# A change to a kernel

A Trainium2 kernel in raw Bass. Each change is traced through the code before it is run; then its result is given, and at the end why.

## The inputs

From the reference program:

~~~python
D_MODEL = 1024
BATCH = 1
SEQ = 1024
DEPTH = 2
N_MIXERS = 2
N_SWA_LAYERS = (DEPTH + 1) // 2
N_DIFF_LAYERS = DEPTH // 2
HEAD_DIM = 64
QBLK = 128
SWA_HEADS = D_MODEL // HEAD_DIM
SWA_KV_HEADS = SWA_HEADS // 4
SWA_GROUP = SWA_HEADS // SWA_KV_HEADS
WINDOW = 128
KBLK = QBLK + 2 * WINDOW
SWA_QKV_WIDTH = (SWA_HEADS + 2 * SWA_KV_HEADS) * HEAD_DIM
DIFF_HEADS = D_MODEL // (2 * HEAD_DIM)
DIFF_VDIM = 2 * HEAD_DIM
DIFF_QKV_WIDTH = 2 * DIFF_HEADS * HEAD_DIM * 2 + DIFF_HEADS * DIFF_VDIM
N_GROUPS = 4
EXPERTS_PER_GROUP = 8
N_EXPERTS = N_GROUPS * EXPERTS_PER_GROUP
TOP_K = 2
D_EXPERT = D_MODEL // 2
MOE_BLK = 128
NORM_EPS = 1e-6
SUBLN_EPS = 1e-5
kernel_name = "hybrid_swa_diffattn_hmoe_encoder"
_drawn_inputs = setup_inputs
def setup_inputs(seed: int = 0) -> dict:
    key = jax.random.key(seed)
    ks = jax.random.split(key, 20)
    f32 = jnp.float32
    nrm = lambda k, shape, scale: jax.random.normal(k, shape, f32) * scale
    return {
        "x": jax.random.normal(ks[0], (BATCH, SEQ, D_MODEL), f32),
        "norm_mix": 1.0 + nrm(ks[1], (DEPTH, D_MODEL), 0.02),
        "norm_ffn": 1.0 + nrm(ks[2], (DEPTH, D_MODEL), 0.02),
        "swa_w_qkv": nrm(ks[3], (N_SWA_LAYERS, D_MODEL, SWA_QKV_WIDTH), D_MODEL ** -0.5),
        "swa_w_o": nrm(ks[4], (N_SWA_LAYERS, SWA_HEADS * HEAD_DIM, D_MODEL), (SWA_HEADS * HEAD_DIM) ** -0.5),
        "swa_sink": nrm(ks[5], (N_SWA_LAYERS, SWA_HEADS), 0.5),
        "diff_w_qkv": nrm(ks[6], (N_DIFF_LAYERS, D_MODEL, DIFF_QKV_WIDTH), D_MODEL ** -0.5),
        "diff_w_o": nrm(ks[7], (N_DIFF_LAYERS, DIFF_HEADS * DIFF_VDIM, D_MODEL), (DIFF_HEADS * DIFF_VDIM) ** -0.5),
        "diff_lambda": nrm(ks[8], (N_DIFF_LAYERS, 4, HEAD_DIM), 0.1),
        "diff_subln": 1.0 + nrm(ks[9], (N_DIFF_LAYERS, DIFF_VDIM), 0.02),
        "moe_w_group": nrm(ks[10], (DEPTH, D_MODEL, N_GROUPS), D_MODEL ** -0.5),
        "moe_b_group": nrm(ks[11], (DEPTH, N_GROUPS), 0.01),
        "moe_w_router": nrm(ks[12], (DEPTH, D_MODEL, N_EXPERTS), D_MODEL ** -0.5),
        "moe_b_router": nrm(ks[13], (DEPTH, N_EXPERTS), 0.01),
        "moe_w_gate": nrm(ks[14], (DEPTH, N_EXPERTS, D_MODEL, D_EXPERT), D_MODEL ** -0.5),
        "moe_w_up": nrm(ks[15], (DEPTH, N_EXPERTS, D_MODEL, D_EXPERT), D_MODEL ** -0.5),
        "moe_w_down": nrm(ks[16], (DEPTH, N_EXPERTS, D_EXPERT, D_MODEL), D_EXPERT ** -0.5),
        "final_norm": 1.0 + nrm(ks[17], (D_MODEL,), 0.02),
    }
def setup_inputs(seed=0):
    import zlib
    import numpy as np
    out = dict(_drawn_inputs(seed))
    spreads = {}
    factors = {}
    for name, (base, spread) in spreads.items():
        noise = np.random.default_rng([zlib.crc32(name.encode()), seed]).standard_normal(out[name].shape)
        drawn = base * np.exp(spread * noise) if base else spread * noise
        out[name] = jnp.asarray(drawn.astype(out[name].dtype))
    for name, factor in factors.items():
        out[name] = (out[name] * factor).astype(out[name].dtype)
    return out
~~~

## The kernel

This version passes the check below. Parts that the changes do not touch are left out, as marked.

~~~python
import math
from contextlib import ExitStack
import concourse.bass as bass
from concourse import mybir
F32 = mybir.dt.float32
F32R = mybir.dt.float32r
I32 = mybir.dt.int32
ALU = mybir.AluOpType
ACT = mybir.ActivationFunctionType
AX = mybir.AxisListType.X
P = 128
T = 1024
D = 1024
NT = T // P
KD = D // P
HALF = 512
HEAD = 64
Q_SCALE = HEAD ** -0.5
NORM_EPS = 1e-6
SUBLN_EPS = 1e-5
MASKED = -1e30
HALVES = (slice(0, 64), slice(64, 128))
GROUPS = 4
PER_GROUP = 8
EXPERTS = GROUPS * PER_GROUP
HIDDEN = 512
KH = HIDDEN // P
TOP_K = 2
CAP = 96
SPARE = T * TOP_K // CAP
ROWS = EXPERTS + SPARE
COLS = ROWS + 2
STEPS = T // CAP
PIECE = KD * HIDDEN // 2
EARLY = 4
class Step:
    def __init__(self, eng, sem, base=0):
        self.eng, self.sem, self.base, self.n = eng, sem, base, 0
    def __call__(self, instruction):
        self.n += 1
        instruction.then_inc(self.sem, 1)
        self.eng.wait_ge(self.sem, self.base + self.n)
def wait_count(eng, sem, count):
    if not (isinstance(count, int) and count == 0):
        eng.wait_ge(sem, count)
def wait_apart(eng, sem, count, passed):
    eng.wait_ge(sem, count)
    eng.sem_inc(passed, 1)
class Trunk:
    def __init__(self, nc, stack):
        self.nc, self.stack, self.used = nc, stack, []
    def sem(self, name):
        handle = self.nc.alloc_semaphore(name=name)
        self.used.append(handle)
        return handle
    def lasting_sem(self, name):
        return self.nc.alloc_semaphore(name=name)
    def clear_semaphores(self):
        numbers = sorted(h.num for h in self.used)
        spans = []
        for n in numbers:
            if spans and spans[-1][1] == n:
# ... lines 63 to 69 stand in the diff
                    pool.sem_clear(range(a, b))
        for h in self.used:
            self.nc.release_semaphore(h)
        self.used = []
def setup(t):
    nc = t.nc
    keep = t.stack.enter_context
    t.x = keep(nc.sbuf_tensor("x_res", [P, NT, D], F32))
    t.ident = keep(nc.sbuf_tensor("ident", [P, P], F32))
    t.zero_col = keep(nc.sbuf_tensor("zero_col", [P, 1], F32))
    t.eps_col = keep(nc.sbuf_tensor("eps_col", [P, 1], F32))
    t.weight = keep(nc.sbuf_tensor("choice_weight", [P, 2, NT], F32))
    t.router = Router(t, keep)
    t.out_slot = keep(nc.sbuf_tensor("choice_slot", [P, 2 * NT], I32))
    t.shared = keep(nc.sbuf_tensor("shared", [P, 3 * 4 * 3 * P], F32))
    t.first_back = [t.shared[:, i * D:(i + 1) * D] for i in range(EARLY)]
    t.first_gathered = [t.lasting_sem(f"first_back_{i}") for i in range(EARLY)]
    t.first_count = [0] * EARLY
    made = t.sem("const_made")
    with nc.Block() as block:
        @block.gpsimd
        def _(pool):
            pool.memset(t.ident[:, :], 0.0).then_inc(made, 1)
            pool.memset(t.zero_col[:, :], 0.0)
            pool.memset(t.eps_col[:, :], NORM_EPS)
            pool.wait_ge(made, 1)
            pool.affine_select(out=t.ident[:, :], in_=t.ident[:, :], compare_op=ALU.not_equal, fill=1.0,
                               base=0, pattern=[[-1, P]], channel_multiplier=1).then_inc(made, 1)
class Router:
    def __init__(self, t, keep):
        sb = lambda what, *shape: keep(t.nc.sbuf_tensor(f"router_{what}", [P, *shape], F32))
        self.w, self.b, self.gain = sb("w", KD, GROUPS + EXPERTS), sb("b", GROUPS + EXPERTS), sb("gain", KD)
        self.loaded = t.lasting_sem("router_loaded")
    def load(self, sp, args, i):
        cut = GROUPS
        by_block = lambda a: a.rearrange("(k p) n -> p k n", p=P)
        sp.dma_start(self.w[:, :, 0:cut], by_block(args["moe_w_group"][i])).then_inc(self.loaded, 16)
        sp.dma_start(self.w[:, :, cut:], by_block(args["moe_w_router"][i])).then_inc(self.loaded, 16)
        sp.dma_start(self.b[:, 0:cut], args["moe_b_group"][i].unsqueeze(0).broadcast_to((P, GROUPS))).then_inc(self.loaded, 16)
        sp.dma_start(self.b[:, cut:], args["moe_b_router"][i].unsqueeze(0).broadcast_to((P, EXPERTS))).then_inc(self.loaded, 16)
        sp.dma_start(self.gain[:, :], args["norm_ffn"][i].rearrange("(k p) -> p k", p=P),
                     allow_slow_non_contiguous=True).then_inc(self.loaded, 16)
class Resident:
    def complete(self, eng, tt):
        pass
    def add(self, dve, tt):
        pass
class Loaded(Resident):
    def __init__(self, t, x_rows):
        self.t, self.x_rows = t, x_rows
        self.loaded = [t.sem(f"x_loaded_{i}") for i in range(NT // 2)]
    def load(self, sp):
        for i, loaded in enumerate(self.loaded):
            sp.dma_start(self.t.x[:, 2 * i:2 * i + 2, :], self.x_rows[2 * i * P:2 * (i + 1) * P, :]
                         .rearrange("(a p) n -> p a n", p=P)).then_inc(loaded, 16)
    def complete(self, eng, tt):
        eng.wait_ge(self.loaded[tt // 2], 16)
def gather_back(t, pool, m, into, landed):
    tt, c = divmod(m, 2)
    pool.indirect_dma_start(out=into, out_offset=None, in_=t.dram[1],
                            in_offset=bass.IndirectOffsetOnAxis(t.out_slot[:, c * NT + tt:c * NT + tt + 1], 0)).then_inc(landed, 16)
class Combined:
    def __init__(self, t, name, more=()):
        self.t, self.buffers = t, t.first_back + list(more)
        self.gathered = t.first_gathered + [t.sem(f"{name}_back_{i}") for i in range(len(more))]
        self.base = list(t.first_count) + [0] * len(more)
        for i in range(EARLY):
            t.first_count[i] += 2 * NT // len(self.buffers)
        self.added = t.sem(f"{name}_added")
    def gather(self, pool):
        bufs = len(self.buffers)
        for m in range(EARLY, 2 * NT):
            if m >= bufs:
                pool.wait_ge(self.added, m - bufs + 1)
            gather_back(self.t, pool, m, self.buffers[m % bufs], self.gathered[m % bufs])
    def add(self, dve, tt):
        bufs = len(self.buffers)
        for c in range(TOP_K):
            m = 2 * tt + c
# ... lines 149 to 176 left out
        at = tt % self.tiles_T
# ... lines 178 to 274 left out
        at = 0
# ... lines 276 to 366 left out
def windowed_attention(t, gain, w_qkv, w_o, sink, x_rows, args):
# ... lines 368 to 374 left out
    before = [sum(tiles[:i]) for i in range(NT)]
    TILES = sum(tiles)
    with ExitStack() as ctx:
# ... lines 378 to 409 left out
        v_turned, v_rows_ready = t.sem("a0_v_turned"), t.sem("a0_v_rows_ready")
# ... lines 411 to 416 left out
        with nc.Block() as block:
            @block.sync
# ... lines 419 to 431 left out
            @block.gpsimd
# ... lines 433 to 438 left out
            @block.scalar
# ... lines 440 to 491 left out
            @block.vector
            def _(dve):
# ... lines 494 to 514 left out
                def group(g, last_group):
                    own = Step(dve, dve_own, OWN * g)
                    own(dve.tensor_copy(sink4[:, :], sinks[:, bass.ds(g * QH, QH)]))
                    def value_rows(b):
# ... lines 519 to 522 left out
                        last.then_inc(v_rows_ready, 1)
# ... lines 524 to 598 left out
            @block.tensor
            def _(pe):
                def group(g, first_group):
# ... lines 602 to 607 left out
                    def head_scores(i):
                        n = 8 * g + i
                        a, b = blocks[i]
                        if i == 0:
                            pe.wait_ge(parts_ready, 6 * g + 4)
                        if i == 3:
                            pe.wait_ge(parts_ready, 6 * g + 6)
                        for h in range(QH):
                            if i >= 1:
                                pe.wait_ge(biased, 4 * (n - 1) + h + 1)
                            for k_part in (k_hi, k_lo):
                                last = pe.matmul(S[:, h, 0:tiles[i] * P], q_parts[:, h, i * P:(i + 1) * P],
                                                 k_part[:, a * P:(b + 1) * P], start=(k_part is k_hi), stop=(k_part is k_lo))
                            last.then_inc(scores, 1)
# ... lines 622 to 647 left out
                    for o in range(6):
# ... lines 649 to 652 left out
                        if o == 4:
                            head_scores(0)
                            value_rows(0)
                    head_scores(1)
                    value_rows(1)
                    for i in range(NT):
                        if i + 2 < NT:
                            head_scores(i + 2)
                        if i == 0:
                            pe.wait_ge(v_rows_ready, 2 * g + 2)
                        product(i)
                group(0, True)
                with pe.Fori(1, KV) as g:
                    group(g, False)
                for tt in range(NT):
                    out_proj.tensor(pe, tt)
def route(t, name, gain, layer, moe):
    nc = t.nc
    NL = GROUPS + EXPERTS
    PAD = EXPERTS // 2
    PARTS = ((0, NT // 2), (NT // 2, NT))
    with ExitStack() as ctx:
        sb = lambda *a: ctx.enter_context(nc.sbuf_tensor(*a))
        ps = lambda *a: ctx.enter_context(nc.psum_tensor(*a))
        turn_banks = ps(f"{name}_T", [P, 4, HALF], F32)
        L_ps = ps(f"{name}_L", [P, 2, HALF], F32)
        turned = lambda tt: turn_banks[:, 2 * (tt % 2):2 * (tt % 2) + 2, :].rearrange("p b (k n) -> p (b k) n", k=4)
        R_ps = ps(f"{name}_R", [P, HALF], F32)
        C_ps = ps(f"{name}_C", [P, HALF], F32)
        table_ps, owner_ps = L_ps[0:CAP, 0, 0:2 * COLS], L_ps[0:1, 1, 0:P]
        BUFS, router = 4, t.router
        gain_b = sb(f"{name}_gain", [P, D], F32)
        junk = sb(f"{name}_junk", [P, D], F32)
        hn = sb(f"{name}_rows", [P, BUFS, D], F32)
        xT = sb(f"{name}_xT", [P, 2, KD, P], F32)
        ssq, rms, rstd = (sb(f"{name}_{what}", [P, NT], F32) for what in ("ssq", "rms", "rstd"))
        w_sb = sb(f"{name}_w", [P, KD, NL], F32)
        lT = moe.xg[0:NL, 0:T]
        lg = sb(f"{name}_lg", [P, NT, NL], F32)
        below = sb(f"{name}_below", [P, P], F32)
        ones = sb(f"{name}_ones", [P, P], F32)
        below_r, ones_r = sb(f"{name}_below_r", [P, P], F32R), sb(f"{name}_ones_r", [P, P], F32R)
        count_i = sb(f"{name}_count_i", [P, CAP], I32)
        count_up = sb(f"{name}_count_up", [P, CAP], F32)
        count_dn = sb(f"{name}_count_dn", [P, CAP], F32)
        at_i, tile_i = sb(f"{name}_at_i", [P, 1], I32), sb(f"{name}_tile_i", [P, 2, NT], I32)
        at = sb(f"{name}_at", [P, 1], F32)
        tile = sb(f"{name}_tile", [P, 2 * NT], F32)
        in_lo = lambda a, n: moe.lo[1][:, a:a + 2 * NT * n].rearrange("p (c n) -> p c n", n=n)
        place_hot, token_hot = in_lo(0, CAP), in_lo(2 * NT * CAP, 2 * COLS)
        row_hot = junk[:, 0:2 * NT * COLS].rearrange("p (c n) -> p c n", n=COLS)
        listed = sb(f"{name}_listed", [CAP, COLS], F32)
        v = lambda what, *shape: sb(f"{name}_{what}", [P, *shape], F32)
        gm, gh, gs = v("gm", NT), v("gh", NT, GROUPS), v("gs", NT, GROUPS)
        gd, gsum, pg = v("gd", NT, GROUPS), v("gsum", NT), v("pg", NT)
        le = v("le", NT, EXPERTS)
        top = v("top", 2, NT)
        seen = v("seen", NT, EXPERTS)
        code = v("code", 2, NT)
        hot = v("hot", 2, NT * EXPERTS)
        hots = sb(f"{name}_hots", [P, NT + 1, EXPERTS], F32R)
        diff, ex, den = v("diff", NT), v("ex", NT), v("den", NT)
        pick = v("pick", 2, NT * EXPERTS)
        place, extra0, more = v("place", 2 * NT), v("extra0", 2 * NT), v("more", 2 * NT)
        over = v("over", EXPERTS * STEPS)
        runs, first = v("runs", 2, PAD + EXPERTS), v("first", EXPERTS)
        stepped = v("stepped", 2 * NT * STEPS)
        expert, row, slot_of_row = (v(what, 2 * NT) for what in ("expert", "row", "slot_of_row"))
        owner_cmp, owner = v("owner_cmp", EXPERTS), v("owner", 1)
        steps_of = v("steps_of", STEPS)
        s = lambda what: t.sem(f"{name}_{what}")
        made, fixed = s("made"), s("fixed")
        gain_loaded, squared, rms_ready, inverted, rows_ready = (s(n) for n in
                                                                 ("gain_loaded", "squared", "rms", "inverted", "rows_ready"))
        x_turned, xT_ready, logits_done, lT_ready, lg_done = (s(n) for n in
                                                              ("x_turned", "xT_ready", "logits_done", "lT_ready", "lg_done"))
        w_scaled = s("w_scaled")
        rows_stored = [s(f"rows_stored_{i}") for i in range(BUFS)]
        own_s, act_in, act_out = s("own"), s("act_in"), s("act_out")
# ... lines 732 to 738 stand in the diff
                for piece in range(2):
                    moe.load(sp, 0, piece, 0)
                for tt in range(NT):
                    sp.wait_ge(rows_ready, tt + 1)
                    sp.dma_start(moe.hn_rows[tt * P:(tt + 1) * P, :], hn[:, tt % BUFS, :]).then_inc(rows_stored[tt % BUFS], 16)
                for w in range(1, 3):
                    for piece in range(2):
                        moe.load(sp, w, piece, 0)
                for stored in rows_stored:
                    sp.wait_ge(stored, 16 * NT // BUFS)
            @block.gpsimd
            def _(pool):
                pool.memset(ones[:, :], 1.0).then_inc(made, 1)
                pool.iota(count_i[:, :], pattern=[[1, CAP]], base=0, channel_multiplier=0).then_inc(made, 1)
                pool.iota(at_i[:, :], pattern=[[0, 1]], base=0, channel_multiplier=1).then_inc(made, 1)
                pool.iota(tile_i[:, :, :], pattern=[[0, 2], [1, NT]], base=0, channel_multiplier=0).then_inc(made, 1)
                pool.wait_ge(made, 1)
                pool.affine_select(out=below[:, :], in_=ones[:, :], compare_op=ALU.is_gt, fill=0.0, base=0,
                                   pattern=[[1, P]], channel_multiplier=-1).then_inc(made, 1)
                for stored in rows_stored:
                    pool.wait_ge(stored, 16 * NT // BUFS)
                pool.wait_ge(table_ready, 1)
                moe.gather(pool, moe.table[:, 0:1])
            @block.scalar
            def _(act):
                def logits_out(part):
                    a, b = PARTS[part]
                    act.wait_ge(logits_done, b)
                    act.copy(lT[:, a * P:b * P], L_ps[0:NL, part, :]).then_inc(lT_ready, 1)
                for tt in range(NT):
                    if tt:
                        act.wait_ge(squared, tt)
                    act.activation(junk[:, :], t.x[:, tt, :], ACT.Square, bias=t.zero_col[:, :],
                                   accum_out=ssq[:, tt:tt + 1]).then_inc(squared, 1)
                    if tt == PARTS[1][0] + 1:
                        logits_out(0)
                    act.wait_ge(x_turned, tt + 1)
                    if tt >= 2:
                        act.wait_ge(logits_done, tt - 1)
                    act.copy(xT[:, tt % 2, :, :], turned(tt)).then_inc(xT_ready, 1)
                    act.wait_ge(squared, tt + 1)
                    act.activation(rms[:, tt:tt + 1], ssq[:, tt:tt + 1], ACT.Sqrt, bias=t.eps_col[:, :],
                                   scale=1.0 / D).then_inc(rms_ready, 1)
                logits_out(1)
                act.wait_ge(act_in, 2)
                act.activation(gd[:, :, :], gd[:, :, :], ACT.Exp, bias=t.zero_col[:, :]).then_inc(act_out, 1)
                act.wait_ge(act_in, 3)
                act.activation(ex[:, :], diff[:, :], ACT.Exp, bias=t.zero_col[:, :]).then_inc(act_out, 1)
                for w in range(2):
                    for piece in range(2):
                        act.wait_ge(moe.raw_loaded[w][piece], 16)
                        moe.high_part(act, w, piece)
            @block.tensor
            def _(pe):
                def turn(tt):
                    if tt >= 2:
                        pe.wait_ge(xT_ready, tt - 1)
                    for k in range(KD):
                        last = pe.transpose(turn_banks[:, 2 * (tt % 2) + k // 4, k % 4 * P:(k % 4 + 1) * P],
                                            t.x[:, tt, k * P:(k + 1) * P], t.ident[:, :])
                    last.then_inc(x_turned, 1)
                def logits(tt):
                    part, at = divmod(tt, NT // 2)
                    pe.wait_ge(xT_ready, tt + 1)
                    for k in range(KD):
                        last = pe.matmul(L_ps[0:NL, part, at * P:(at + 1) * P], w_sb[:, k, :], xT[:, tt % 2, k, :],
                                         start=(k == 0), stop=(k == KD - 1))
                    last.then_inc(logits_done, 1)
                def by_token(part):
                    pe.wait_ge(lT_ready, part + 1)
                    if part:
                        pe.wait_ge(act_in, part)
                    for tt in range(*PARTS[part]):
                        last = pe.transpose(R_ps[:, tt * NL:(tt + 1) * NL], lT[:, tt * P:(tt + 1) * P], t.ident[0:NL, 0:NL])
                    last.then_inc(lg_done, 1)
                def counts(part):
                    a, b = PARTS[part]
                    pe.wait_ge(hot_ready, part + 1)
                    last = NT + 1 if part == 0 else b
# ... lines 818 to 844 left out
            @block.vector
# ... lines 846 to 977 left out
def differential_attention(t, gain, w_qkv, w_o, lam, subln, lambda_init, x_rows, args):
# ... lines 979 to 983 left out
    with ExitStack() as ctx:
# ... lines 985 to 1016 left out
        vT_ready, v_turned, v_rows_ready = (t.sem(f"a1_{n}") for n in ("vT_ready", "v_turned", "v_rows_ready"))
# ... lines 1018 to 1023 left out
        with nc.Block() as block:
            @block.sync
# ... lines 1026 to 1037 left out
            @block.gpsimd
# ... lines 1039 to 1044 left out
            @block.scalar
            def _(act):
# ... lines 1047 to 1049 left out
                def head(h, last_head):
# ... lines 1051 to 1064 left out
                    for o in range(6):
# ... lines 1066 to 1077 left out
                        else:
                            act.copy(vT[:, cols], out).then_inc(vT_ready, 1)
                            act.wait_ge(v_turned, 2 * h + n + 1)
                            act.copy(v_rows[:, 4 * n:4 * n + 4, :], TB[:, n, :].rearrange("p (a b) -> p a b", b=VD))\
                               .then_inc(v_rows_ready, 1)
# ... lines 1083 to 1115 left out
            @block.vector
# ... lines 1117 to 1176 left out
                                                                scalar=Q_SCALE, in1=q_parts[part, c, cols].bitcast(F32),
                                                                op0=ALU.mult, op1=ALU.subtract)
                            elif j == 1:
                                for there in HALVES:
                                    last = dve.tensor_tensor(k_lo[there, c, cols], out[part],
                                                             k_hi[part, c, cols].bitcast(F32), ALU.subtract)
                        if j < 2:
                            last.then_inc(parts_ready, 1)
                        if n == 1 and j < 2 and not last_head:
                            projections.low_part(dve, h + 1, j)
                        if o == 4:
                            biased_scores(0)
                            mix(0)
                    for i in range(NT):
                        if i + 1 < NT:
                            biased_scores(i + 1)
                        if i >= 2:
                            head_out(i - 2)
                        if i > 0:
                            mix(i)
                        if i == 4 and not last_head:
                            projections.low_part(dve, h + 1, 2)
                    head_out(NT - 2)
                    head_out(NT - 1)
                    own(dve.tensor_scalar(bias[:, :], bias[:, :], 2.0 ** (-8.0 / HEADS), None, ALU.mult))
                    assert own.n == OWN
                with dve.Fori(0, HEADS - 1) as h:
                    head(h, False)
                head(HEADS - 1, True)
                own = Step(dve, prep, prepared)
                dve.wait_ge(rms_out, 1)
                own(dve.reciprocal(o_rstd[:, :, :], o_rms[:, :, :]))
                def scale(tt):
                    dve.tensor_tensor(o_rows[:, tt, :, :], o_rows[:, tt, :, :],
                                      o_rstd[:, tt, :].unsqueeze(2).broadcast_to((P, HEADS, VD)), ALU.mult).then_inc(scaled, 1)
                def o_part(tt):
                    for b in range(2):
                        dve.wait_ge(out_proj.o_hi_done, 2 * tt + b + 1)
                        part = slice(b * HALF, (b + 1) * HALF)
                        dve.scalar_tensor_tensor(out=out_proj.o_lo[:, tt % 2, part], in0=TB[:, b, :], scalar=sub_g[:, :],
                                                 in1=out_proj.o_hi[:, tt % 2, part].bitcast(F32),
                                                 op0=ALU.mult, op1=ALU.subtract).then_inc(out_proj.o_lo_done, 1)
                scale(0)
                scale(1)
                o_part(0)
                for tt in range(NT):
                    if tt + 2 < NT:
                        scale(tt + 2)
                    if tt + 1 < NT:
                        o_part(tt + 1)
                    out_proj.vector(dve, tt)
            @block.tensor
            def _(pe):
                def head(h, first_head):
                    def value_rows(b):
                        pe.wait_ge(vT_ready, 2 * h + b + 1)
                        for a in range(4):
                            last = pe.transpose(TB[:, b, a * P:(a + 1) * P], vT[:, (4 * b + a) * P:(4 * b + a + 1) * P],
                                                t.ident[:, :])
                        last.then_inc(v_turned, 1)
                    def head_scores(i):
                        n = NT * h + i
                        for c in range(2):
                            if i >= 1:
                                pe.wait_ge(biased, 2 * (n - 1) + c + 1)
                            for b in range(2):
                                for k_part in (k_hi, k_lo):
                                    last = pe.matmul(S[:, 2 * c + b, :], q_parts[:, c, i * P:(i + 1) * P],
                                                     k_part[:, c, b * HALF:(b + 1) * HALF],
                                                     start=(k_part is k_hi), stop=(k_part is k_lo))
                            last.then_inc(scores, 1)
                    def product(i):
                        n = NT * h + i
                        pe.wait_ge(mixed_ready, n + 1)
                        for b in range(2):
                            if i >= 1:
                                pe.wait_ge(mixT_ready, 2 * (n - 1) + b + 1)
                            for a in range(4):
                                k = 4 * b + a
# ... lines 1256 to 1261 stand in the diff
                            if k % 4 == 0:
                                pe.wait_ge(mixT_ready, 2 * n + k // 4 + 1)
                            last = pe.matmul(O[:, i % 2, 0:VD], mixT[:, i % 2, k * P:(k + 1) * P], v_rows[:, k, :],
                                             start=(k == 0), stop=(k == KD - 1))
                        last.then_inc(pv_done, 1)
                    for o in range(6):
                        (j, n), out = projections.order[o], projected(o)
                        if o == 4:
                            pe.wait_ge(parts_ready, 4 * h + 1)
                        projections.tensor(pe, out, h, o, first_head)
                        if o == 4:
                            pe.wait_ge(parts_ready, 4 * h + 4)
                            head_scores(0)
# ... lines 1275 to 1285 stand in the diff
                    head(h, False)
                def turn_o(tt):
                    pe.wait_ge(scaled, tt + 1)
                    for b in range(2):
                        if tt >= 1:
                            pe.wait_ge(out_proj.o_lo_done, 2 * (tt - 1) + b + 1)
                        for a in range(4):
                            last = pe.transpose(TB[:, b, a * P:(a + 1) * P], o_rows[:, tt, 4 * b + a, :], t.ident[:, :])
                        last.then_inc(o_turned, 1)
                turn_o(0)
                for tt in range(NT):
                    if tt + 1 < NT:
                        turn_o(tt + 1)
                    out_proj.tensor(pe, tt)
def final_norm(t, gain, out):
    nc = t.nc
    BUFS = 8
    with ExitStack() as ctx:
        sb = lambda *a: ctx.enter_context(nc.sbuf_tensor(*a))
        back = sb("f_back", [P, BUFS - EARLY, D], F32)
        source = Combined(t, "f", [back[:, i, :] for i in range(BUFS - EARLY)])
        gain_b, junk = sb("f_gain", [P, D], F32), sb("f_junk", [P, D], F32)
        rows = sb("f_rows", [P, NT, D], F32)
        ssq, rms, rstd = sb("f_ssq", [P, NT], F32), sb("f_rms", [P, NT], F32), sb("f_rstd", [P, NT], F32)
        gain_loaded, squared, rms_ready, chain, ready, stored = (
            t.sem(f"f_{n}") for n in ("gain_loaded", "squared", "rms_ready", "chain", "ready", "stored"))
        with nc.Block() as block:
            @block.sync
            def _(sp):
                sp.dma_start(gain_b[:, :], gain.broadcast_to((P, D))).then_inc(gain_loaded, 16)
                for tt in range(NT):
                    sp.wait_ge(ready, tt + 1)
                    sp.dma_start(out[0, tt * P:(tt + 1) * P, :], rows[:, tt, :]).then_inc(stored, 16)
                sp.wait_ge(stored, 16 * NT)
            @block.gpsimd
            def _(pool):
                source.gather(pool)
            @block.scalar
            def _(act):
                for tt in range(NT):
                    source.complete(act, tt)
                    if tt:
                        act.wait_ge(squared, tt)
                    act.activation(junk[:, :], t.x[:, tt, :], ACT.Square, bias=t.zero_col[:, :],
                                   accum_out=ssq[:, tt:tt + 1]).then_inc(squared, 1)
                    act.wait_ge(squared, tt + 1)
                    act.activation(rms[:, tt:tt + 1], ssq[:, tt:tt + 1], ACT.Sqrt, bias=t.eps_col[:, :],
                                   scale=1.0 / D).then_inc(rms_ready, 1)
            @block.vector
            def _(dve):
                source.add(dve, 0)
                for tt in range(NT):
                    if tt + 1 < NT:
                        source.add(dve, tt + 1)
                    dve.wait_ge(rms_ready, tt + 1)
                    dve.reciprocal(rstd[:, tt:tt + 1], rms[:, tt:tt + 1]).then_inc(chain, 1)
                    if tt == 0:
                        dve.wait_ge(gain_loaded, 16)
                    dve.wait_ge(chain, tt + 1)
                    dve.scalar_tensor_tensor(out=rows[:, tt, :], in0=t.x[:, tt, :], scalar=rstd[:, tt:tt + 1],
                                             in1=gain_b[:, :], op0=ALU.mult, op1=ALU.mult).then_inc(ready, 1)
class Experts:
    def __init__(self, t, name, w_gate, w_up, w_down, dram, ctx):
        nc = t.nc
        sb = lambda *a: ctx.enter_context(nc.sbuf_tensor(*a))
        self.t, self.name = t, name
        self.weights = (w_gate, w_up, w_down)
        self.hn_rows, self.out_rows = dram
        self.raw = [sb(f"{name}_raw_gate", [P, KD * HIDDEN], F32), t.shared[:, 0:KD * HIDDEN],
                    sb(f"{name}_raw_down", [P, KD * HIDDEN], F32)]
        self.table = sb(f"{name}_table", [CAP, COLS], I32)
        self.control = sb(f"{name}_control", [1, COLS + 1], I32)
        self.xg = sb(f"{name}_xg", [CAP, D], F32)
        s = lambda what: t.sem(f"{name}_{what}")
        self.gathered = t.lasting_sem(f"{name}_gathered")
        names = ("gate", "up", "down")
        self.raw_loaded = [[s(f"{w}_loaded_{piece}") for piece in range(2)] for w in names]
        self.hi_done, self.lo_done = ([s(f"{w}_{n}") for w in names] for n in ("hi_done", "lo_done"))
        self.hi, self.lo = ([sb(f"{name}_{n}_{w}", [P, KD * HIDDEN], F32R) for w in names[:2]] for n in ("hi", "lo"))
    def load(self, sp, w, piece, expert, to=None):
        to = w if to is None else to
        k = KH if w == 2 else KD
        cut = slice(piece * PIECE, (piece + 1) * PIECE)
        rows = self.weights[w][expert].rearrange("(p k) n -> p (k n)", k=k) if isinstance(expert, int) else \
            self.weights[w][bass.ds(expert, 1)].rearrange("e (p k) n -> p (e k n)", k=k)
        sp.dma_start(self.raw[to][:, cut], rows[:, cut]).then_inc(self.raw_loaded[to][piece], 16)
    def high_part(self, act, w, piece):
        cut = slice(piece * PIECE, (piece + 1) * PIECE)
        act.copy(self.hi[w][:, cut], self.raw[w][:, cut]).then_inc(self.hi_done[w], 1)
    def low_part(self, eng, w, b, piece):
        eng.wait_ge(self.hi_done[w], 2 * b + piece + 1)
        cut = slice(piece * PIECE, (piece + 1) * PIECE)
        eng.tensor_tensor(self.lo[w][:, cut], self.raw[w][:, cut], self.hi[w][:, cut].bitcast(F32), ALU.subtract)\
           .then_inc(self.lo_done[w], 1)
    def gather(self, pool, rows):
        pool.indirect_dma_start(out=self.xg[:, :], out_offset=None, in_=self.hn_rows,
                                in_offset=bass.IndirectOffsetOnAxis(rows, 0)).then_inc(self.gathered, 16)
    def run(self):
        t, nc, name = self.t, self.t.nc, self.name
        with ExitStack() as ctx:
            sb = lambda *a: ctx.enter_context(nc.sbuf_tensor(*a))
            ps = lambda *a: ctx.enter_context(nc.psum_tensor(*a))
            self.hi.append(sb(f"{name}_hi_down", [P, KH * D], F32R))
            self.lo.append(sb(f"{name}_lo_down", [P, KH * D], F32R))
            hi, lo, lo_done = self.hi, self.lo, self.lo_done
            pick, xg, gathered = sb(f"{name}_pick", [CAP, 1], I32), self.xg, self.gathered
            x_hi, x_lo = sb(f"{name}_x_hi", [P, KD * CAP], F32R), sb(f"{name}_x_lo", [P, KD * CAP], F32R)
            gated = sb(f"{name}_gated", [CAP, HIDDEN], F32)
            hid = sb(f"{name}_hid", [CAP, HIDDEN], F32)
            h_hi, h_lo = sb(f"{name}_h_hi", [P, KH * CAP], F32R), sb(f"{name}_h_lo", [P, KH * CAP], F32R)
            y = sb(f"{name}_y", [CAP, D], F32)
            G, U, HT = ps(f"{name}_G", [P, HALF], F32), ps(f"{name}_U", [P, HALF], F32), ps(f"{name}_HT", [P, HALF], F32)
            Y, XT = ps(f"{name}_Y", [P, 2, HALF], F32), ps(f"{name}_XT", [P, 2, HALF], F32)
            s = lambda what: t.sem(f"{name}_{what}")
            gate_done, up_done, down_done = s("gate_done"), s("up_done"), s("down_done")
            picked, x_turned, x_hi_done, x_lo_done = s("picked"), s("x_turned"), s("x_hi"), s("x_lo")
            gated_done, hid_done, h_turned, h_hi_done, h_lo_done = s("gated"), s("hid"), s("h_turned"), s("h_hi"), s("h_lo")
            pick_seen = s("pick_seen")
            y_copied, y_stored = s("y_copied"), s("y_stored")
            def steady_blocks(eng):
                return eng.value_load(self.control[0:1, 0:1], min_val=EXPERTS - 3, max_val=ROWS - 3)
            def in_turn(eng, step):
                last = steady_blocks(eng) + 2
                step(0, True, False)
                step(1, False, False)
                with eng.Fori(2, last) as b:
# ... lines 1412 to 1418 stand in the diff
                        sp.wait_ge(lo_done[w], 2 * b + piece - 1)
                        self.load(sp, w, piece, expert)
                    def expert_of(b):
                        return sp.value_load(self.control[0:1, bass.ds(b + 1, 1)], min_val=0, max_val=EXPERTS - 1)
                    last = steady_blocks(sp) + 2
                    for w in range(3):
                        for piece in range(2):
                            load(w, piece, 1, 1)
                    second = expert_of(2)
                    for w in range(2):
                        for piece in range(2):
                            load(w, piece, 2, second)
                    with sp.Fori(2, last) as b:
                        following, expert = expert_of(b + 1), expert_of(b)
                        for w in range(2):
                            for piece in range(2):
                                load(w, piece, b + 1, following)
                        for piece in range(2):
                            load(2, piece, b, expert)
                    expert = expert_of(last)
                    for piece in range(2):
                        sp.wait_ge(lo_done[0], 2 * last + 1 + piece)
                        self.load(sp, 2, piece, expert, 0)
                @block.gpsimd
                def _(pool):
                    def gather(b):
                        pool.wait_ge(gathered, 16 * b)
                        pool.tensor_copy(pick[:, :], self.table[:, b:b + 1] if isinstance(b, int) else self.table[:, bass.ds(b, 1)])\
                            .then_inc(picked, 1)
                        pool.wait_ge(x_turned, b)
                        wait_apart(pool, picked, b, pick_seen)
                        self.gather(pool, pick[:, :])
                    def store(b):
                        pool.wait_ge(y_copied, b + 1)
                        rows = self.out_rows.rearrange("(r c) n -> r c n", c=CAP)
                        pool.dma_start(rows[b] if isinstance(b, int) else rows[bass.ds(b, 1)].rearrange("r c n -> (r c) n"),
                                       y[:, :]).then_inc(y_stored, 16)
                    last = steady_blocks(pool) + 2
                    for b in range(1, 4):
                        gather(b)
                    store(0)
                    with pool.Fori(2, last - 1) as b:
                        gather(b + 2)
                        store(b - 1)
                    for b in (last - 2, last - 1, last):
                        store(b)
                    wait_apart(pool, y_stored, 16 * (last + 1), pick_seen)
                    for m in range(EARLY):
                        gather_back(t, pool, m, t.first_back[m], t.first_gathered[m])
                def times(pe, out, left, right, K, N, piece):
                    (l_hi, l_lo), (r_hi, r_lo) = left, right
                    for k in range(piece * K // 2, (piece + 1) * K // 2):
                        rows = slice(k * CAP, (k + 1) * CAP)
                        for n in range(N // HALF):
                            cols = slice(k * N + n * HALF, k * N + (n + 1) * HALF)
                            pe.matmul(out[n], l_hi[:, rows], r_hi[:, cols], start=(k == 0), stop=False)
                            pe.matmul(out[n], l_lo[:, rows], r_hi[:, cols], start=False, stop=False)
                            last = pe.matmul(out[n], l_hi[:, rows], r_lo[:, cols], start=False, stop=(k == K - 1))
                    return last
                @block.tensor
                def _(pe):
                    def turn_x(b):
                        pe.wait_ge(gathered, 16 * (b + 1))
                        wait_count(pe, x_lo_done, 2 * b)
                        for half in range(2):
                            for k in range(4):
                                kk = 4 * half + k
                                last = pe.transpose(XT[:, half, k * CAP:(k + 1) * CAP], xg[:, kk * P:(kk + 1) * P],
                                                    t.ident[0:CAP, 0:CAP])
                        last.then_inc(x_turned, 1)
                    def turn_h(b):
                        pe.wait_ge(hid_done, b + 1)
                        wait_count(pe, h_lo_done, b)
                        for k in range(KH):
                            last = pe.transpose(HT[:, k * CAP:(k + 1) * CAP], hid[:, k * P:(k + 1) * P],
                                                t.ident[0:CAP, 0:CAP])
                        last.then_inc(h_turned, 1)
                    def down(b, last=False):
                        w = 0 if last else 2
                        pe.wait_ge(h_lo_done, b + 1)
                        wait_count(pe, y_copied, b)
# ... lines 1500 to 1524 left out
                @block.scalar
                def _(act):
# ... lines 1527 to 1538 left out
                    def y_part(b):
                        act.wait_ge(down_done, 2 * b + 2)
                        wait_count(act, y_stored, 16 * b)
                        act.copy(y[:, :].rearrange("q (n m) -> q n m", n=2), Y[0:CAP, :, :]).then_inc(y_copied, 1)
# ... lines 1543 to 1566 left out
                @block.vector
# ... lines 1568 to 1611 left out
def program(nc, args, out, stages=99):
    with ExitStack() as stack:
# ... lines 1614 to 1631 left out
        with nc.Block() as block:
            @block.sync
# ... lines 1634 to 1654 left out
~~~

## The check

Each version is built for the chip and then run in the instruction-level simulator with its race detector on. The run must end, and the outputs must be finite and agree with the reference within bounds. A version can fail by a data race, a semaphore race, a deadlock, NaN or inf, wrong values, a read of memory that it has not written, or a refusal by the build. The simulator fills memory that was never written with NaN and refuses most reads of bytes that still belong to an earlier tile.

## Change 1, to the kernel above

~~~diff
--- before.py
+++ after.py
@@ -63,7 +63,7 @@
                 spans[-1][1] = n + 1
             else:
                 spans.append([n, n + 1])
-        with self.nc.Block() as block:
+        with self.nc.Block(no_gpsimd_drain=True) as block:
             @block.gpsimd
             def _(pool):
                 for a, b in spans:
@@ -732,7 +732,7 @@
         owners_counted, owners_turned = s("owners_counted"), s("owners_turned")
         hot_ready, counted, slots_hot, tabled = s("hot_ready"), s("counted"), s("slots_hot"), s("tabled")
         table_ready = s("table_ready")
-        with nc.Block() as block:
+        with nc.Block(no_gpsimd_drain=True) as block:
             @block.sync
             def _(sp):
                 sp.dma_start(gain_b[:, :], gain.broadcast_to((P, D))).then_inc(gain_loaded, 16)
@@ -1256,6 +1256,8 @@
                                 last = pe.transpose(TB[:, b, a * P:(a + 1) * P], mixed[:, i % 2, k * P:(k + 1) * P],
                                                     t.ident[:, :])
                             last.then_inc(m_turned, 1)
+                        if i + 3 < NT:
+                            head_scores(i + 3)
                         if i >= 2:
                             pe.wait_ge(o_ready, n - 1)
                         for k in range(KD):
@@ -1275,11 +1277,9 @@
                             value_rows(0)
                     head_scores(1)
                     value_rows(1)
+                    head_scores(2)
+                    pe.wait_ge(v_rows_ready, 2 * h + 2)
                     for i in range(NT):
-                        if i + 2 < NT:
-                            head_scores(i + 2)
-                        if i == 0:
-                            pe.wait_ge(v_rows_ready, 2 * h + 2)
                         product(i)
                 head(0, True)
                 with pe.Fori(1, HEADS) as h:
@@ -1412,7 +1412,7 @@
                     step(b, False, False)
                 step(last, False, True)
                 return last
-            with nc.Block() as block:
+            with nc.Block(no_gpsimd_drain=True) as block:
                 @block.sync
                 def _(sp):
                     def load(w, piece, b, expert):
~~~

### Trace

1. The hunks, in order.
- Hunk 1 (`clear_semaphores`): the block becomes `nc.Block(no_gpsimd_drain=True)`. It touches the `sem_clear` ranges over `self.used`.
- Hunk 2 (`route`): same flag. It touches the pool queue with `made`, `rows_stored`, `table_ready`, and the `moe.gather` into `xg` on `gathered`.
- Hunk 3 (`product(i)` in `differential_attention`): adds `head_scores(i + 3)` for `i + 3 < NT`, after the `m_turned` increments and before the `o_ready` wait and the value matmuls. It touches `S`, `scores` and `biased`.
- Hunk 4 (`head`): `head_scores(2)` and `pe.wait_ge(v_rows_ready, 2 * h + 2)` move in front of the loop, and `head_scores(i + 2)` leaves the loop.
- Hunk 5 (`Experts.run`): same flag. It touches `pick`, `y_stored`, `pick_seen`, `first_back` and `first_gathered`.

2. PE order before and after, for one head, with s = `head_scores` and p = `product`.
Before: s0, v0, s1, v1, s2, wait `v_rows_ready`, p0, s3, p1, s4, p2, ..., s7, p5, p6, p7.
Hunk 4 alone: s2 and the `v_rows_ready` wait were issued at i = 0 ahead of p0, and they still stand there. That part of the stream is identical.
After: p(i) splits into T(i), the transposes, and M(i), the value matmuls. The order is T0, s3, M0, T1, s4, M1, ..., T4, s7, M4, T5, M5, T6, M6, T7, M7.
The only real move is that s(i+3) now precedes M(i) where it used to follow it. All eight tiles s0 to s7 are still issued once and in order, so `scores` still gains 16 per head. No wait is removed.

3. Is `S` overwritten before DVE has read it? `head_scores` carries its own guard: `pe.wait_ge(biased, 2 * (n - 1) + c + 1)` for `i >= 1`.
For h = 0: s3 waits `biased` 5 and 6, and s7 waits 13 and 14. For h = 1, s3 has n = 11 and waits 21 and 22. These count the DVE reads of the previous tile per component c, and they travel with the moved call. Banks `2 * c + b` are unchanged, and each group opens with `start=(k_part is k_hi)`. The wait closes the hazard.

4. Can the earlier s(i+3) form a cycle? It needs `biased` for tile i+2 before M(i) is issued, so DVE must reach `biased_scores(i + 2)` without `pv_done` of tile i.
The DVE order from the printed loop is: bs0, mix0; i=0: bs1; i=1: bs2, mix1; i=2: bs3, ho0, mix2; i=3: bs4, ho1, mix3; i=4: bs5, ho2, mix4; i=5: bs6, ho3, mix5; i=6: bs7, ho4, mix6; i=7: ho5, mix7; then ho6, ho7. Here ho = `head_out`, the reader of `O`.
- First trip: s3 needs bs2. DVE before it holds bs0, mix0, bs1; with bs2 itself they need s0 to s2, all issued earlier.
- Second trip: s4 needs bs3, preceded by mix1. `head_out(0)` comes after bs3. M0 is already issued at this point in any case.
- Middle trip: s5, ahead of M2, needs bs4, preceded by ho0 and mix2. ho0 needs M0, which is issued.
- Last trip: s7, ahead of M4, needs bs6, preceded by ho2 and mix4. ho2 needs M2, and T4 has already consumed mix4.
In general bs(i+2) sits in iteration i+1 ahead of ho(i-1) and mix(i+1), so everything before it on DVE depends on at most M(i-2). There are two tiles of slack.

5. The ACT leg of the same question. The bodies of `biased_scores`, `mix`, `head_out` and the ACT loop are left out, so their waits are not read here.
One bound follows from the passing order: s2 precedes p0 there and needs bs1, and s(j+2) precedes T(j), so bs(j+1) completes without T(j) or M(j). With j = i+1, bs(i+2) completes without p(i+1). The remaining gap is a dependence of bs(i+2) on M(i) alone, through ACT. `mixT[:, i % 2, ...]` has two slots, so a copy for tile j can depend on M(j-2) for slot reuse. A copy that waits on M(i) is the one for tile i+2, which needs T(i+2), already excluded. No printed line builds the cycle.

6. Neighbours of the moved call on PE. T(i) writes `TB`, s(i+3) writes `S`, and M(i) writes `O[:, i % 2, 0:VD]`. These lie in separate banks, and no accumulation group is open when s(i+3) is issued: the `O` group starts at `k == 0` after it. M(i) keeps `pe.wait_ge(o_ready, n - 1)` and `pe.wait_ge(mixT_ready, 2 * n + k // 4 + 1)`.
At the head's end, M5 to M7 still follow s7, as p5 to p7 did. The projection for the next head therefore meets the same preceding waits. `q_parts`, `k_hi` and `k_lo` are read slightly earlier, but after `pe.wait_ge(parts_ready, 4 * h + 4)`, which stands before s0.

7. The flag itself. The Trainium skill does not say what `no_gpsimd_drain` does at a block's end. The name points to a dropped drain of the pool engine, so each block is tested for pool work still in flight at its end.

8. Hunk 2. The pool compute is five instructions, each with `.then_inc(made, 1)`. The waits on `made` at higher counts are in left-out lines. `table_ready`, which pool awaits last, comes after the routing that uses `below`, `ones` and the iotas, so that work is finished early. The last pool instruction is the gather on `self.gathered = t.lasting_sem(...)`. Its readers are guarded by `pe.wait_ge(gathered, 16 * (b + 1))` (16 for b = 0) and `pool.wait_ge(gathered, 16 * b)` (16 for b = 1). The index source `moe.table` is allocated in `Experts` and outlives `route`. `lT` aliases `xg`, and its last PE read precedes `table_ready`, unchanged by the diff.

9. Hunk 5. The `pick` copies are each awaited by `wait_apart(pool, picked, b, pick_seen)`. Stores 0 to `last` are covered by `wait_apart(pool, y_stored, 16 * (last + 1), pick_seen)` before the gathers read `t.dram[1]`. The four final `gather_back` DMAs signal `first_gathered`, a lasting semaphore outside the cleared ranges, and `Combined` takes those semaphores for its consumer. `t.out_slot` and `t.shared` are kept for the whole program. `raw[1]` shares bytes with `first_back`; the last `down_done`, `y_copied` and `y_stored` chain stands before the gathers as it did. A lasting semaphore on each tail DMA indicates that completion was never taken from the drain.

10. Hunk 1. This block holds only `pool.sem_clear(range(a, b))`. The question is whether later increments of reallocated semaphores by other engines stay ordered after the clear. Nothing here writes data that needs draining, and the block boundary remains. Whether the boundary still orders the clear is builder behaviour that is not printed, so no fault follows from the visible lines.

11. Weighing. The PE reordering keeps every wait and count, and the DVE order leaves slack against a cycle. The riskiest new access is s(i+3) writing `S` ahead of M(i), closed by `pe.wait_ge(biased, 2 * (n - 1) + c + 1)`. The residual risks are a semaphore race around the undrained clear, a race from a tail gather, and a cycle in the unseen ACT loop, none shown by a printed line. The version is expected to pass.

Verdict before the run: it passes the check (chance of passing: 72 in 100).

### Result

The version failed with a semaphore race.

~~~text
SemaphoreRace: Pool (I-7735) drains, which waits for semaphore $206  to reach 512, the software DGE's count for the DMAs it queued on it, but the semaphore is at 0 after being decremented or cleared by Pool (I-4810) without a dma_reset: on hardware Pool is still waiting (dma_reset the semaphore before clearing it).
~~~

## Trying a fix

The message says that Pool's drain I-7735 waits for $206 to reach 512, although Pool's clear I-4810 had zeroed it. $206 is likely `y_stored`: `store` puts software DGE DMAs on it, it comes from `t.sem` and so joins the cleared ranges, and 16 * (last + 1) is 512 at last = 31. `wait_apart` sees the stores land but does not settle the drain's own count. Hunk 5 removed the drain before the clear, so a later block's drain meets the stale target. A repair must drain or reset between the stores and the clear. The end of the `Experts.run` block is that place; a drain ending the clear's block comes too late. `route` queues its only Pool DMA on the lasting `gathered`, so its flag and the clear's can stay.

~~~diff
--- before.py
+++ after.py
@@ -1413,5 +1413,5 @@
                 step(last, False, True)
                 return last
-            with nc.Block(no_gpsimd_drain=True) as block:
+            with nc.Block() as block:
                 @block.sync
                 def _(sp):
~~~

With the default drain back, Pool settles `y_stored` at its full count, along with `gathered` and `first_gathered`, before `clear_semaphores` runs, so no later drain inherits a cleared target. The patch brings no new count or space. What remains is the clear's own undrained block, `route` in the second layer, and the earlier `head_scores(i + 3)` against the left-out ACT loop. The printed waits cover all three. Chance of passing: 88 in 100.

The patched version passed the check.

The pass bears out that the missing drain was the fault; that $206 is `y_stored` stays likely, and the patched version was not run on a chip. It cures the fault, but gives up hunk 5: the block's end again waits for the four `gather_back` DMAs. "A repair must drain or reset" is too strong: taking `y_stored` from `t.lasting_sem` would keep it out of the cleared ranges. "The printed waits cover all three" is false: the ACT loop is left out.

## Why change 1 failed

The rule comes from the message and the patch: Pool's drain waits for the software DGE's own count on each semaphore whose Pool DMAs are not yet settled, so a clear of a semaphore whose count a later drain still has to meet needs a `dma_reset` first. Before the change, the drain at the end of the `Experts.run` block likely met that count while the semaphore still held it. The message says that Pool keeps waiting on hardware, which means a hang.

The trace in hindsight. Step 9 stopped short. It closed the stores with "covered by `wait_apart(pool, y_stored, 16 * (last + 1), pick_seen)`". That is true of the data: the wait shows that it landed. The step assumed that landing was all the drain guarded.

It noted that `first_gathered` is "a lasting semaphore outside the cleared ranges", yet never asked the same of `y_stored`. In the flagged blocks Pool's DMAs signal `gathered`, `first_gathered` and `y_stored`, and only the last comes from `s(...)`.

Step 10 asked about "later increments of reallocated semaphores" and not about a later drain, so "no fault follows from the visible lines" passed over the clear that failed. Step 11 listed a race "around the undrained clear" without naming this mechanism.

The counts in steps 2 to 4 and 8 recount correctly. The trace named no second fault, and the patched version keeps the PE reordering and the flags of hunks 1 and 2.

To carry over. When `no_gpsimd_drain=True` is added to a block, list every semaphore that Pool-issued DMAs in that block, or before it since Pool's last drain, increment and check that none is cleared before Pool's next drain without a `dma_reset` first. A wait for the full count covers the data, not the drain's own count.
